# A change to a kernel

A Trainium2 kernel in raw Bass. Each change is traced through the code before it is run; then its result is given, and at the end why.

## The inputs

From the reference program:

~~~python
D_MODEL = 1024
BATCH = 1
SEQ = 512
DEPTH = 2
CHUNK = 64
SB_BLOCK = 128
EPS = 1e-6
GLA_HEADS = 4
GLA_HEAD_K = 64
GLA_HEAD_V = 128
GLA_DK = GLA_HEADS * GLA_HEAD_K
GLA_DV = GLA_HEADS * GLA_HEAD_V
GLA_GATE_RANK = 16
GLA_GATE_NORMALIZER = 16.0
SB_HEADS = 8
SB_HEAD_DIM = 64
SB_D = SB_HEADS * SB_HEAD_DIM
MIX_WIDTH = GLA_DV + SB_D
IN_WIDTH = 2 * GLA_DK + 2 * GLA_DV + GLA_GATE_RANK + 3 * SB_D
CONV_WIDTH = 31
D_FF = -(-8 * D_MODEL // (3 * 256)) * 256
N_EVEN = (DEPTH + 1) // 2
N_ODD = DEPTH // 2
N_MIXERS = 2
HEAD_DIM = 64
V_DIM = 2 * HEAD_DIM
N_HEADS = D_MODEL // V_DIM
QK_WIDTH = N_HEADS * 2 * HEAD_DIM
V_WIDTH = N_HEADS * V_DIM
ROT_DIM = HEAD_DIM // 4
ROPE_THETA = 500000.0
Q_BLOCK = 128
CONV_WIDTH_2 = 3
CONV_DIM = D_MODEL
D_FF_2 = 4 * D_MODEL
N_ATTN = (DEPTH + 1) // 2
N_CONV = DEPTH // 2
_drawn_inputs = setup_inputs
def setup_inputs(seed=0):
    out = dict(first_inputs(seed))
    for name, value in second_inputs(seed + 1).items():
        if name != "x":
            out[name + "_2"] = value
    return out
def setup_inputs(seed=0):
    import zlib
    import numpy as np
    out = dict(_drawn_inputs(seed))
    spreads = {}
    factors = {'hy_sb_q_norm': 4.013,
     'hy_sb_k_norm': 4.421,
     'attn_lambda_q2_2': 7.912,
     'attn_lambda_k2_2': 6.676,
     'attn_subln_g_2': 4.758,
     'norm_mixer_post_2': 3.661,
     'norm_mlp_pre_2': 3.684,
     'norm_mlp_post_2': 3.978,
     'attn_lambda_q1_2': 64.0,
     'attn_lambda_k1_2': 8.0}
    for name, (base, spread) in spreads.items():
        noise = np.random.default_rng([zlib.crc32(name.encode()), seed]).standard_normal(out[name].shape)
        drawn = base * np.exp(spread * noise) if base else spread * noise
        out[name] = __import__('jax').numpy.asarray(drawn.astype(out[name].dtype))
    for name, factor in factors.items():
        out[name] = (out[name] * factor).astype(out[name].dtype)
    return out
~~~

## The kernel

This version passes the check below. Parts that the changes do not touch are left out, as marked.

~~~python
from contextlib import ExitStack
import numpy as np
import concourse.bass as bass
from concourse import mybir
F32 = mybir.dt.float32
F32R = mybir.dt.float32r
ACT = mybir.ActivationFunctionType
ALU = mybir.AluOpType
AX = mybir.AxisListType
P = 128
T = 512
D = 1024
KB = D // P
# ... lines 14 to 16 left out
LN_EXP = "natural_log_exp_and_others"
# ... lines 18 to 30 left out
T_GK, T_GQ, T_GV, T_GR, T_SV, T_SB, T_WO = 0, 2, 4, 8, 12, 16, 32 - 8
# ... lines 32 to 35 left out
T_DV = T_FF1 + 68
T_DA = T_DV + 8
T_DO = T_DA + 16
T_MLP0 = T_DO + 8
T_SC = T_MLP0 + 64
# ... lines 41 to 60 left out
class Tile:
    def __init__(self, n, rounds=0):
        self.n, self.rounds = n, rounds
        self.slot = n % RING
    def plus(self, d):
        return Tile(self.n + d, self.rounds)
    @property
    def count(self):
        return self.rounds * RING + (self.n + 1)
    @property
    def loaded(self):
        return self.rounds * 16 + 16 * (self.n // RING + 1)
def build(nc, x_t, stream, w_glr, w_gate, vecs, consts, out_t):
    with ExitStack() as ctx:
# ... lines 75 to 78 left out
        ps = ctx.enter_context(nc.psum_tensor("ps", [P, 8, 512], F32))
        flat = ps[:].rearrange("p b c -> p (b c)")
        h = sb("h", [P, KB, T])
        xh, xl = sb("xh", [P, KB, T], F32R), sb("xl", [P, KB, T], F32R)
# ... lines 83 to 88 left out
        sq = sb("sq", [P, 2, T])
        acc = sb("acc", [P, T])
# ... lines 91 to 96 left out
        def cst(name, rows=slice(None), cols=None):
            a, n = _consts[name]
            return const[rows, a:a + (cols or n)]
# ... lines 100 to 113 left out
        A = {}
        hyb = ExitStack()
# ... lines 116 to 125 left out
        A.update(arena(tg=(2, T), ts=(2, T), tu=(2, T), th=(2, T)))
        A.update(arena(t1=(2, T), t2=(2, T), t3=(2, T), ub=(2, T + PAD), pr=(4, T), pa=(2, T), odd=(2, T),
                       dg=(2, TAPS_PE, P), wt=(2, TAPS_PE), cv=(KB, T), mu=(T,)))
        A.update(arena(dv=(TB, D), draw=(2, T), dsh=(2, T), dq=(2, 2, T), vh=(2, TB, P), ex=(2, 2, T),
                       da=(2, T), aT=(1280,), dot=(T,), nm=(2, 2), sm=(2, 2), rc=(2, 2),
                       r1=(2, 1)))
        A.update(arena(m=(KB, T), mr=(2, T), mh=(2, T), cb=(2, T), cc=(2, T), cx=(2, T), uc=(2, T + 2),
                       cy=(2, T)))
# ... lines 134 to 137 left out
        evac_done = sem("evac_done")
# ... lines 139 to 142 left out
        sq_ready, acc_ready = sem("sq_ready"), sem("acc_ready")
        sum_ready = sem("sum_ready")
# ... lines 145 to 151 left out
        S = {}
# ... lines 153 to 167 left out
            for n in ("silu", "hid"):
                s(f"ff{f}_{n}")
            s(f"mlp{f}_hid")
# ... lines 171 to 177 stand in the diff
        def _(sp):
            for name in CREDITED:
                sp.sem_inc(s(name), CREDIT)
# ... lines 181 to 202 left out
        def _(act):
            def split_hi(t):
# ... lines 205 to 207 left out
                act.wait_ge(loaded[a.slot], a.loaded)
                act.wait_ge(tile_done, t.count)
                act.activation(whi[:, a.slot], raw[:, a.slot], ACT.Copy).then_inc(whi_ready, 1)
            def square_block(name, k, src):
                if k < 2 and SUM[name]:
                    act.wait_ge(sum_ready, SUM[name])
                    act.wait_ge(acc_ready, ACC[name])
                elif k >= 2:
                    act.wait_ge(acc_ready, ACC[name] + k - 1)
                act.activation(sq[:, k % 2], src, ACT.Square).then_inc(sq_ready, 1)
            def pre_block(name, k):
                act.activation(xh[:, k], h[:, k], ACT.Copy, scale=col("pre", 8 * PRE[name] + k)).then_inc(xh_ready, 1)
                square_block(name, k, h[:, k])
            def inv_rms(name, n):
                act.preload_act_table_set(LN_EXP)
                act.wait_ge(sum_ready, SUM[name] + 1)
                if SUM[name]:
                    act.wait_ge(rrow_ready, SUM[name])
                act.activation(lnb[:], ps[:, 4], ACT.Ln, scale=1.0 / n, bias=EPS).then_inc(ln_ready, 1)
                act.wait_ge(ln_ready, SUM[name] + 1)
# ... lines 228 to 233 left out
            def down_tile(t, k, name):
                if name:
                    act.wait_ge(evac_done, t.count)
# ... lines 237 to 270 left out
            for j in range(4):
                act.wait_ge(evac_done, T_GR + j + 1)
# ... lines 273 to 292 left out
            def square_qk(p, c):
                t = Tile(T_SB + 2 * p + c)
                act.wait_ge(evac_done, t.count)
                act.activation(A["ssq"][:, c], A["sraw"][:, c], ACT.Square).then_inc(s("sb_sq"), 1)
                split_hi(t)
            def rms_qk(p, c):
                n = 2 * p + c
                act.wait_ge(s("sb_sum"), n + 1)
                act.wait_ge(s("grr_ready"), GLA_HEADS)
                if n:
                    act.wait_ge(s("sb_rr"), n)
                act.activation(lnb[:], ps[:, c], ACT.Ln, scale=1.0 / 64, bias=EPS).then_inc(s("sb_ln"), 1)
                act.wait_ge(s("sb_ln"), n + 1)
                if p:
                    act.wait_ge(s("sb_qn"), n - 1)
                act.activation(A["srr"][:, c], lnb[:], ACT.Exp, scale=-0.5,
                               bias=float(-np.log(8.0)) if c == 0 else 0.0).then_inc(s("sb_rr"), 1)
# ... lines 310 to 328 left out
                act.activation(yh[r, 4 + p], ps[r, b], ACT.Copy).then_inc(s("sb_yh"), 1)
            act.preload_act_table_set(LN_EXP)
            gla_rms(0)
            gla_rms(1)
# ... lines 333 to 340 stand in the diff
                act.activation(yh[:, hh], A["gv"][:, hh], ACT.Copy).then_inc(yh_ready, 1)
            act.wait_ge(y_ready, GLA_HEADS)
            for p in range(SB_PAIRS):
                soft_exp(p, 0)
# ... lines 345 to 355 left out
                if p < SB_PAIRS - 1:
                    rms_qk(p + 1, 0)
                    rms_qk(p + 1, 1)
# ... lines 359 to 362 left out
            def swiglu(f, t0, following):
                name = f"ff{f}"
                inv_rms(name, D)
                def up(g, i, q0):
                    for u in (0, 1):
                        tg = Tile(t0 + 2 * u, g * 6 + i)
                        act.wait_ge(evac_done, tg.count)
# ... lines 370 to 387 left out
            with act.Fori(0, 4) as i:
                act.preload_act_table_set("sigmoid_and_others")
                for u in (0, 1):
                    split_hi(Tile(T_PW1 + 2 * u, i))
                    t = Tile(T_PW1 + 2 * u + 1, i)
                    act.wait_ge(evac_done, t.count)
# ... lines 394 to 398 left out
                    for m in range(TAPS_POOL):
                        k = TAPS_PE + m
                        free = max(m - 4, 1) if m >= 4 else 0
                        act.wait_ge(s("cv_padd"), i * (2 * adds) + (u * adds + free) + CREDIT)
                        act.activation(A["pr"][:, (u * TAPS_POOL + m) % 4], A["ub"][:, u, k:k + T], ACT.Copy,
                                       scale=vec[:, bass.ds(i * (2 * TAPS) + (_cols["w_dw"] + u * TAPS + k), 1)])\
                           .then_inc(s("cv_prod"), 1)
            for k in range(KB):
                act.wait_ge(s("cen_ready"), k + 1)
                if k >= 2:
                    act.wait_ge(s("var_mm"), k - 1)
                else:
                    act.wait_ge(sum_ready, SUM["lnvar"])
                act.activation(sq[:, k % 2], A["cv"][:, k], ACT.Square).then_inc(s("cen_sq"), 1)
            inv_rms("lnvar", D)
# ... lines 414 to 424 left out
            act.preload_act_table_set(LN_EXP)
            for j in range(3):
# ... lines 427 to 429 left out
                split_hi(Tile(T_DV + j))
            inv_rms("da", D)
            inv_rms_col(2)
            for j in range(3, 8):
                split_hi(Tile(T_DV + j))
            def head_pair(i, before, fill):
# ... lines 436 to 442 left out
                def copy_T(e, u):
                    n, kv, at = 4 * e + u, (u + 1) * P, P * u * (u + 1) // 2
                    act.wait_ge(s("da_T"), i * 8 + (n + 1))
                    act.activation(A["aT"][:, at:at + kv], ps[:, 6, 0:kv], ACT.Copy).then_inc(s("da_aT"), 1)
                def out_square(e):
                    act.wait_ge(s("da_o"), i * 2 + (e + 1) + CREDIT)
                    act.activation(sq[:, 0], ps[:, 7], ACT.Square).then_inc(s("da_sq"), 1)
# ... lines 450 to 486 left out
            def to_m(t0, which, k0=0):
                for k in range(KB):
                    t = Tile(t0 + k)
                    act.wait_ge(evac_done, t.count)
# ... lines 491 to 495 left out
            def mlp(f, t0):
                name = f"mlp{f}"
                inv_rms(name, D)
                def up(g, i):
                    for j in range(4):
                        t = Tile(t0 + j, g * 4 + i)
                        act.wait_ge(evac_done, t.count)
# ... lines 503 to 529 left out
        def _(dve):
            def split_lo(t):
                if t.n + RING >= NT:
                    return
                a = t.plus(RING)
                dve.wait_ge(whi_ready, a.count)
                dve.tensor_tensor(wlo[:, a.slot], raw[:, a.slot], whi[:, a.slot].bitcast(F32), ALU.subtract)\
                   .then_inc(wlo_ready, 1)
# ... lines 538 to 541 left out
            def scaled(dst, t, bank):
                dve.wait_ge(tile_done, t.count)
                dve.tensor_tensor(dst, ps[:, bank], rrow[:], ALU.mult).then_inc(evac_done, 1)
            def post_norm(which):
                a = POST[which]
                following = {"da": "mlp0", "mlp0": "sc", "sc": "mlp1"}.get(which)
                dve.wait_ge(rrow_ready, SUM[which + "_post"] + 1)
# ... lines 549 to 575 left out
            for t in range(TB):
                last = dve.tensor_scalar(A["gk"][:, t], ps[:, t, 0:256], rcol[:, t:t + 1], None, ALU.mult)
                if t % 2:
                    last.then_inc(evac_done, 1)
            split_lo(Tile(0))
            split_lo(Tile(1))
            for j in range(2):
                dve.wait_ge(tile_done, T_GQ + j + 1)
                dve.scalar_tensor_tensor(A["gq"][:, j], ps[:, 2 + j], 64 ** -0.5, rrow[:], ALU.mult, ALU.mult)\
                   .then_inc(evac_done, 1)
                split_lo(Tile(T_GQ + j))
# ... lines 587 to 589 left out
            for n in range(T_GV, T_GR):
                split_lo(Tile(n))
            dve.wait_ge(tile_done, T_GR)
            for t in range(TB):
                dve.tensor_scalar(A["gv"][:, t], ps[:, t], rcol[:, t:t + 1], None, ALU.mult).then_inc(evac_done, 1)
# ... lines 595 to 597 left out
            for j in range(4):
                scaled(A["sr"][:, j], Tile(T_GR + j), j)
                split_lo(Tile(T_GR + j))
            dve.wait_ge(s("dec_ready"), 1)
            for n in range(8):
                if n % 2 == 0:
                    dve.wait_ge(s("upd_ready"), n // 2 + 1)
                for j in range(2):
                    u = 2 * (n // 2) + j
                    upd = ps[:, 4 + 2 * (n % 2) + u // 4, (u % 4) * P:(u % 4 + 1) * P]
                    if n == 0:
                        dve.tensor_copy(A["S"][:, n, j], upd).then_inc(s("state_ready"), 1)
                    else:
# ... lines 611 to 621 stand in the diff
                                         A["S"][:, 2 * hh:2 * hh + 2].rearrange("p a j v -> p (a j v)"), ALU.mult,
                                         ALU.mult).then_inc(s("gt_ready"), 1)
                dve.wait_ge(s("gt_ready"), hh + 1)
                dve.wait_ge(s("silu_r"), 4)
                dve.tensor_tensor(A["gv"][:, hh], A["gv"][:, hh], A["sr"][:, hh], ALU.mult).then_inc(s("gy_ready"), 1)
            def take(p, c):
                t = Tile(T_SB + 2 * p + c)
                scaled(A["sraw"][:, c], t, c)
                split_lo(t)
            def norm_qk(p, c):
                dve.wait_ge(s("sb_rr"), 2 * p + c + 1)
                dve.wait_ge(evac_done, T_SB + 2 * p + c + 1)
                dve.scalar_tensor_tensor(A["sqn"][:, c], A["sraw"][:, c], col("sbk" if c else "sbq"),
                                         A["srr"][:, c], ALU.mult, ALU.mult).then_inc(s("sb_qn"), 1)
# ... lines 636 to 648 left out
                   .then_inc(s("sb_yl"), 1)
            gla_out(0)
            gla_out(1)
# ... lines 652 to 659 stand in the diff
                dve.wait_ge(s("gy_ready"), hh + 1)
                dve.tensor_tensor(yl[:, hh], A["gv"][:, hh], yh[:, hh].bitcast(F32), ALU.subtract).then_inc(y_ready, 1)
            for p in range(SB_PAIRS):
# ... lines 663 to 668 left out
                if p < SB_PAIRS - 1:
                    take(p + 1, 1)
                    norm_qk(p + 1, 0)
                    norm_qk(p + 1, 1)
                out_lo(p, 0)
                out_lo(p, 1)
            def add_to_h(t, k, following, bias=None):
                dve.wait_ge(tile_done, t.count)
                if bias:
                    dve.scalar_tensor_tensor(h[:, k], ps[:, t.slot], col(bias, k), h[:, k], ALU.add, ALU.add)\
                       .then_inc(evac_done, 1)
                else:
                    dve.tensor_tensor(h[:, k], ps[:, t.slot], h[:, k], ALU.add).then_inc(evac_done, 1)
                if following:
                    dve.wait_ge(evac_done, t.count)
                    pre_lo(following, k)
                split_lo(t)
            for k in range(KB):
                add_to_h(Tile(T_WO + k), k, "ff0")
            def swiglu(f, t0, following):
                name = f"ff{f}"
                dve.wait_ge(rrow_ready, SUM[name] + 1)
                def up(g, i):
                    for u in (0, 1):
# ... lines 693 to 699 left out
                        dve.wait_ge(evac_done, tu.count)
# ... lines 701 to 703 left out
                        at = bass.ds(i * 2 + u, 1)
# ... lines 705 to 721 left out
            dve.wait_ge(rrow_ready, SUM["pw"] + 1)
# ... lines 723 to 725 left out
            def gated(i, u):
# ... lines 727 to 731 left out
                dve.wait_ge(evac_done, ta.count)
# ... lines 733 to 737 left out
            def own_taps(i, u):
                cvb, at = block_of(A["cv"], i * 2 + u), i * (2 * steps) + u * steps
                dve.wait_ge(s("pw_u"), i * 2 + (u + 1))
                for n in range(own):
# ... lines 742 to 750 left out
                    else:
                        dve.wait_ge(s("cv_chain"), at + (n - 1))
                        dve.scalar_tensor_tensor(chain, A["ub"][:, u, k:k + T], tap, chain, ALU.mult, ALU.add)\
                           .then_inc(s("cv_chain"), 1)
            def join_taps(i, u):
                cvb, at, done = block_of(A["cv"], i * 2 + u), i * (2 * steps) + u * steps, i * 2 + (u + 1)
                dve.wait_ge(s("cv_chain"), at + own)
# ... lines 758 to 761 left out
                dve.wait_ge(s("cv_chain"), at + steps)
# ... lines 763 to 782 left out
            dve.wait_ge(rrow_ready, SUM["lnvar"] + 1)
# ... lines 784 to 805 left out
            dve.wait_ge(rrow_ready, SUM["da"] + 1)
            dve.wait_ge(rcol_ready, 2)
            for r in range(2):
# ... lines 809 to 811 left out
                dve.wait_ge(tile_done, T_DV + 4 * r + 4)
                for t in range(TB):
                    dve.tensor_scalar(A["dv"][:, t, 512 * r:512 * r + 512], ps[:, 4 * r + t], rcol[:, t:t + 1], None,
                                      ALU.mult).then_inc(evac_done, 1)
                split_lo(Tile(T_DV + 4 * r + 3))
            swap = [d ^ 8 if d < 16 else d for d in range(32)]
            def rope(c, t, done, split=True):
                dve.wait_ge(tile_done, t.count)
                if not isinstance(done, int) or done > 2:
                    dve.wait_ge(s("da_qn"), done - 2 + CREDIT)
                dve.scalar_tensor_tensor(A["draw"][:, c], ps[:, c], 1.0 if c else 64 ** -0.5, rrow[:], ALU.mult,
                                         ALU.mult).then_inc(evac_done, 1)
                dve.wait_ge(s("lam_ready"), 1)
                dve.wait_ge(evac_done, t.count)
                dve.stream_shuffle(A["dsh"][:, c], A["draw"][:, c], swap).then_inc(s("da_sh"), 1)
                dve.wait_ge(s("da_sh"), done)
                dve.tensor_tensor(A["dsh"][:, c], A["dsh"][:, c], cst("sin"), ALU.mult).then_inc(s("da_shs"), 1)
                if split:
                    split_lo(t)
            def head_pair(i, before, fill):
# ... lines 832 to 836 left out
                def combine(e, u):
# ... lines 838 to 847 left out
                    dve.scalar_tensor_tensor(A["da"][:, p, 0:kv], A["ex"][:, p, 0, 0:kv], A["rc"][:, p, 0:1],
                                             acc[:, 0:kv], ALU.mult, ALU.add).then_inc(s("da_a"), 1)
# ... lines 850 to 886 left out
            def add_to_m(t, k):
                dve.wait_ge(tile_done, t.count)
                dve.tensor_tensor(A["m"][:, k] if isinstance(k, int) else A["m"][:, k].rearrange("p a t -> p (a t)"),
                                  ps[:, t.slot],
                                  A["m"][:, k] if isinstance(k, int) else A["m"][:, k].rearrange("p a t -> p (a t)"),
                                  ALU.add).then_inc(evac_done, 1)
                split_lo(t)
            def set_m(t, k):
                dve.wait_ge(tile_done, t.count)
                dve.tensor_copy(A["m"][:, k], ps[:, t.slot]).then_inc(evac_done, 1)
# ... lines 897 to 900 left out
            def mlp(f, t0):
# ... lines 902 to 904 left out
                dve.wait_ge(rrow_ready, SUM[name] + 1)
                def up(g, i):
                    for j in range(4):
                        t = Tile(t0 + j, g * 4 + i)
                        dve.wait_ge(tile_done, t.count)
                        dve.scalar_tensor_tensor(A["mr"][:, j % 2], ps[:, t.slot], 0.0, rrow[:], ALU.max, ALU.mult)\
                           .then_inc(evac_done, 1)
                        dve.wait_ge(evac_done, t.count)
# ... lines 913 to 917 left out
                        at = bass.ds(i * 4 + j, 1)
                        dve.tensor_tensor(yl[:, at].rearrange("p a t -> p (a t)"), A["mh"][:, j % 2],
                                          yh[:, at].rearrange("p a t -> p (a t)").bitcast(F32), ALU.subtract)\
                           .then_inc(y_ready, 1)
                        split_lo(t)
# ... lines 923 to 933 left out
                post_norm(name)
            mlp(0, T_MLP0)
            dve.memset(A["uc"][:, :, 0:2], 0.0).then_inc(s("sc_zero"), 1)
# ... lines 937 to 948 stand in the diff
                    dve.tensor_tensor(uc[:, 2:], A["cc"][:, u % 2], A["cx"][:, u % 2], ALU.mult).then_inc(s("sc_u"), 1)
                    for k in range(3):
                        dve.wait_ge(s("sc_u"), at + (k + 1))
                        w = vec[:, bass.ds(i * 12 + (_cols["conv_w"] + 3 * u + k), 1)]
                        if k == 0:
                            dve.tensor_scalar(cy, uc[:, 0:T], w, None, ALU.mult).then_inc(s("sc_u"), 1)
# ... lines 955 to 960 stand in the diff
                    dve.wait_ge(s("sc_y"), i * 4 + (u + 1))
                    yat = bass.ds(i * 4 + u, 1)
# ... lines 963 to 969 stand in the diff
            mlp(1, T_MLP1)
# ... lines 971 to 977 stand in the diff
                            pool.wait_ge(sum_ready, SUM[name])
                            pool.wait_ge(acc_ready, ACC[name])
                        pool.tensor_copy(acc[:], sq[:, 0]).then_inc(acc_ready, 1)
                    else:
                        pool.wait_ge(acc_ready, ACC[name] + k)
                        pool.tensor_tensor(acc[:], acc[:], sq[:, k % 2], ALU.add).then_inc(acc_ready, 1)
            sum_squares("hyb")
            for p in range(SB_PAIRS):
                if p == 0:
                    pool.wait_ge(evac_done, T_SB)
# ... lines 988 to 990 left out
                for hh in (0, 1):
                    pool.wait_ge(s("sb_sp"), 2 * p + hh + 1)
                    for r in (0, 512, 896, 1024):
                        last = pool.tensor_tensor(A["sp"][:, hh, r:r + P], A["sp"][:, hh, r:r + P], cst("mask_sb"),
# ... lines 995 to 1030 left out
            def stage(pair, e):
                if not isinstance(pair, int) or pair:
                    pool.wait_ge(s("da_o"), pair * 2 + (e - 1) + CREDIT)
                pool.wait_ge(evac_done, T_DA)
                pool.tensor_copy(A["vh"][:, e], A["dv"][:, :, bass.ds(pair * 256 + e * 128, P)])\
                    .then_inc(s("da_vh"), 1)
            def rotated(pair, e, c):
# ... lines 1038 to 1040 left out
                pool.wait_ge(evac_done, done + T_DA)
                pool.tensor_tensor(A["dq"][:, e, c], A["draw"][:, c], cst("cos"), ALU.mult).then_inc(s("da_rc"), 1)
# ... lines 1043 to 1060 left out
        def _(pe):
            def passes(out, t_hi, t_lo, a_hi, a_lo, first, last, stationary_is_weight=True):
                w = ((t_hi, a_hi), (t_hi, a_lo), (t_lo, a_hi))
                for n, (wt, ac) in enumerate(w):
                    lhs, rhs = (wt, ac) if stationary_is_weight else (ac, wt)
                    mm = pe.matmul(out, lhs, rhs, start=first and n == 0, stop=last and n == 2)
                return mm
            def tile(t, bank, hi, lo, ready=None, base=0, blocks=KB, free=None):
                pe.wait_ge(wlo_ready, t.count)
                if free is None:
                    if t.n >= RING:
                        pe.wait_ge(evac_done, t.count - RING)
                else:
                    pe.wait_ge(evac_done, free)
                w_h = whi[:, t.slot].rearrange("p (k n) -> p k n", k=KB)
                w_l = wlo[:, t.slot].rearrange("p (k n) -> p k n", k=KB)
                for k in range(blocks):
                    if ready is not None:
                        pe.wait_ge(ready, base + (k + 1))
                    mm = passes(ps[:, bank], w_h[:, k], w_l[:, k], hi[:, k], lo[:, k], k == 0, k == blocks - 1)
                mm.then_inc(tile_done, 1)
            def part(t, bank, hi, lo, blocks, free=None, ready=None, base=0):
                if blocks[0] == 0:
                    pe.wait_ge(wlo_ready, t.count)
                    if free is not None:
                        pe.wait_ge(evac_done, free)
                w_h = whi[:, t.slot].rearrange("p (k n) -> p k n", k=KB)
                w_l = wlo[:, t.slot].rearrange("p (k n) -> p k n", k=KB)
                for k in blocks:
                    if ready is not None:
                        pe.wait_ge(ready, base + (k + 1))
                    mm = passes(ps[:, bank], w_h[:, k], w_l[:, k], hi[:, k], lo[:, k], k == 0, k == KB - 1)
                if blocks[-1] == KB - 1:
                    mm.then_inc(tile_done, 1)
            def wide(t, j, rows, cols, bank=0):
                pe.wait_ge(wlo_ready, t.count)
                w_h = whi[:, t.slot].rearrange("p (k n) -> p k n", k=rows)
                w_l = wlo[:, t.slot].rearrange("p (k n) -> p k n", k=rows)
                for tb in range(TB):
                    tok = slice(tb * P, (tb + 1) * P)
                    for k in range(rows):
                        kk = j * rows + k
                        mm = passes(ps[:, bank + tb, 0:cols], w_h[:, k], w_l[:, k], xh[:, kk, tok], xl[:, kk, tok],
# ... lines 1104 to 1113 stand in the diff
                for tb in range(TB):
                    tok = slice(tb * P, (tb + 1) * P)
                    pe.matmul(ps[:, 5, tb:tb + 1], acc[:, tok], cst("ones", cols=1), start=True, stop=False)
                    mm = pe.matmul(ps[:, 5, tb:tb + 1], sq[:, 1, tok], cst("ones", cols=1), start=False, stop=True)
                mm.then_inc(colsum_ready, 1)
            def first_round(t0, hi, lo, hi_ready, ready, base):
                pe.wait_ge(wlo_ready, t0.plus(FIRST - 1).count)
                pe.wait_ge(evac_done, t0.count - 1)
                w_h = [whi[:, j].rearrange("p (k n) -> p k n", k=KB) for j in range(FIRST)]
                w_l = [wlo[:, j].rearrange("p (k n) -> p k n", k=KB) for j in range(FIRST)]
# ... lines 1124 to 1130 left out
                for k in range(1, KB):
                    pe.wait_ge(ready, base + (k + 1))
                    for j in range(FIRST):
                        mm = passes(ps[:, j], w_h[j][:, k], w_l[j][:, k], hi[:, k], lo[:, k], False, k == KB - 1)
                        if k == KB - 1:
                            mm.then_inc(tile_done, 1)
# ... lines 1137 to 1139 left out
            for k in range(KB):
                pe.wait_ge(x_ready, k + 1)
                mm = passes(ps[:, 6], g_h[:, k], g_l[:, k], xh[:, k], xl[:, k], k == 0, k == KB - 1)
            mm.then_inc(s("glr_done"), 1)
            pe.wait_ge(small_in[1], 16)
            col_sum("hyb")
            row_sum("hyb")
# ... lines 1147 to 1152 left out
            for tb in range(TB):
                mm = pe.matmul(ps[:, 6 + tb // 2, (tb % 2) * 256:(tb % 2 + 1) * 256], A["glr"][0:17, tb * P:(tb + 1) * P],
                               A["wg2"][0:17, :], start=True, stop=True)
            mm.then_inc(s("gate_x"), 1)
            pe.wait_ge(evac_done, T_GV)
# ... lines 1158 to 1165 left out
            for j in range(2):
                for tb in range(TB):
                    mm = pe.matmul(ps[:, 6, j * 8 + 2 * tb:j * 8 + 2 * tb + 2], A["la"][:, tb, j * P:(j + 1) * P],
                                   cst("chunk"), start=True, stop=True)
            mm.then_inc(s("suf_ready"), 1)
# ... lines 1171 to 1174 left out
            for tb in range(TB):
                for c in range(2):
                    tok = slice(64 * c, 64 * c + 64)
                    for j in range(2):
                        u = 2 * tb + j
                        for e in range(2):
                            hd = 2 * j + e
                            mm = pe.matmul(ps[64 * e:64 * e + 64, 4 + 2 * c + u // 4, (u % 4) * P:(u % 4 + 1) * P],
# ... lines 1183 to 1186 left out
            pe.wait_ge(evac_done, T_SV)
# ... lines 1188 to 1190 left out
            for hd in range(GLA_HEADS):
                j, r = hd // 2, slice(64 * (hd % 2), 64 * (hd % 2) + 64)
                for n in range(8):
                    tok = slice(n * 64, n * 64 + 64)
                    mm = pe.matmul(ps[:, 4 + hd, tok], A["S"][r, n, j], A["gq"][r, j, tok], start=True, stop=True)
                mm.then_inc(s("go_ready"), 1)
            for j in range(2, 4):
                wide(Tile(T_SV + j), j, 2, 512)
            def gla_sum(hd):
                pe.wait_ge(evac_done, T_SV + 1 + hd % 2)
# ... lines 1201 to 1206 left out
            def qk_part(p, c, blocks):
                if p and blocks[0] == 0:
                    pe.wait_ge(s("sb_ln"), 2 * p + c - 1)
                part(Tile(T_SB + 2 * p + c), c, xh, xl, blocks, free=T_SB + max(2 * p + c - 1, 0))
            def qk_sum(p, c):
                pe.wait_ge(s("sb_sq"), 2 * p + c + 1)
                pe.matmul(ps[:, c], cst("blk64"), A["ssq"][:, c], start=True, stop=True).then_inc(s("sb_sum"), 1)
            def scores(p, hh):
# ... lines 1215 to 1221 left out
                for kb in (0, 1, 3, 2):
                    a, w = start_of[kb], 512 - kb * P
                    mm = pe.matmul(flat[:, b * 512 + a:b * 512 + a + w], A["sqn"][r, 1, kb * P:(kb + 1) * P],
                                   A["sqn"][r, 0, kb * P:512], start=kb != 3, stop=True, skip_group_check=True)
                mm.then_inc(s("sb_z"), 1)
            def accumulate(p, hh):
# ... lines 1228 to 1230 left out
                for kb in range(TB):
# ... lines 1232 to 1238 left out
                    mm = pe.matmul(flat[:, a:a + P], cst_r("ident"), cst_r("neg_sb"), start=False, stop=True,
                                   skip_group_check=True)
                mm.then_inc(s("sb_acc"), 1)
            def values(p, hh):
# ... lines 1243 to 1245 left out
                for kb in range(TB):
                    a, w = start_of[kb], 512 - kb * P
                    mm = pe.matmul(ps[r, b, kb * P:512], A["vp"][:, kb, r], A["sl"][:, hh, a:a + w],
                                   start=kb == 0, stop=kb == TB - 1)
                mm.then_inc(s("sb_o"), 1)
            def between(p, c, blocks):
                if p < SB_PAIRS - 1:
                    qk_part(p + 1, c, blocks)
                else:
# ... lines 1255 to 1258 left out
                    part(Tile(T_WO + c), c, yh, yl, [k for k in blocks if k < KB - 1], free=T_WO)
            gla_sum(0)
            gla_sum(1)
            pe.wait_ge(evac_done, T_SB)
# ... lines 1263 to 1270 stand in the diff
                scores(p, 1)
                between(p, 0, range(KB))
                between(p, 1, range(0, 4))
# ... lines 1274 to 1291 left out
            def swiglu(f, t0, y0):
                name = f"ff{f}"
                tile(Tile(t0), 0, xh, xl, x_ready, 8 * PRE[name])
                row_sum(name)
                for j in range(1, RING):
                    tile(Tile(t0 + j), j, xh, xl)
# ... lines 1298 to 1310 left out
            def conv(i, u):
# ... lines 1312 to 1315 left out
                for k in range(TAPS_PE):
                    mm = pe.matmul(ps[:, 5 + u], A["dg"][:, u, k], A["ub"][:, u, k:k + T], start=k == 0,
                                   stop=k == TAPS_PE - 1)
                mm.then_inc(s("cv_pe"), 1)
# ... lines 1320 to 1334 left out
            pe.matmul(ps[:, 7], cst("ones"), A["mu"][:], start=True, stop=True).then_inc(s("mu_sum"), 1)
            for k in range(KB):
                pe.wait_ge(s("cen_sq"), k + 1)
                mm = pe.matmul(ps[:, 4], cst("ones"), sq[:, k % 2], start=k == 0, stop=k == KB - 1)
                if k < KB - 1:
                    mm.then_inc(s("var_mm"), 1)
            mm.then_inc(sum_ready, 1)
# ... lines 1342 to 1345 left out
            pe.wait_ge(evac_done, T_DV)
            for j in range(4):
                if j == 2:
                    pe.wait_ge(s("lam_p"), 1)
                    pe.matmul(ps[:, 6, 0:2], cst("ones"), lamt[:, 0], start=True, stop=True).then_inc(s("lam_s"), 1)
# ... lines 1351 to 1355 left out
            pe.wait_ge(rrow_ready, SUM["da"] + 1)
# ... lines 1357 to 1360 left out
            def head_pair(i, before, fill):
                def scores(e, u):
# ... lines 1363 to 1368 left out
                    for c in (0, 1):
# ... lines 1370 to 1372 left out
                        mm = pe.matmul(ps[:, b, kv - P:kv], cst_r("ident"), cst_r("neg_da"), start=False, stop=True,
                                       skip_group_check=True)
                    mm.then_inc(s("da_s"), 1)
                def transposes(e, u):
# ... lines 1377 to 1381 left out
                    for b in range(u + 1):
                        mm = pe.transpose(ps[:, 6, b * P:(b + 1) * P], A["da"][:, u % 2, b * P:(b + 1) * P], cst("ident"))
                    mm.then_inc(s("da_T"), 1)
                def values(e, u):
                    n, at = 4 * e + u, P * u * (u + 1) // 2
# ... lines 1387 to 1390 left out
                    for b in range(u + 1):
                        mm = pe.matmul(ps[:, 7, u * P:(u + 1) * P], A["vh"][:, e, b], A["aT"][:, at + b * P:at + b * P + P],
                                       start=b == 0, stop=b == u)
                    if u == 3:
                        mm.then_inc(s("da_o"), 1)
                def norm_sum(done):
                    pe.wait_ge(s("da_sq"), done)
                    pe.matmul(ps[:, 6], cst("ones"), sq[:, 0], start=True, stop=True).then_inc(s("da_sum"), 1)
                def between(e, c, blocks):
                    if fill:
                        part(Tile(T_DA + 4 + 2 * e + c, i), c, xh, xl, blocks, free=i * 4 + (T_DA + 4 + 2 * e + c - 1))
                    elif c == 0:
                        part(Tile(T_DO + e), e, yh, yl, [k for k in blocks if k < 6], free=T_DO, ready=y_ready,
# ... lines 1404 to 1424 left out
                if not fill:
                    pe.wait_ge(s("da_exp"), 2 * 4 * DA_HEADS + CREDIT)
                    for j in (2, 3):
                        part(Tile(T_DO + j), j, yh, yl, range(0, 6))
# ... lines 1429 to 1435 stand in the diff
            head_pair(3, True, False)
            for j in range(4):
                part(Tile(T_DO + j), j, yh, yl, range(6, 8), ready=y_ready, base=Y0["da"])
            for j in range(4, KB):
                tile(Tile(T_DO + j), j % RING, yh, yl)
            row_sum("da_post")
# ... lines 1442 to 1444 left out
            def mlp(f, t0, y0):
                name = f"mlp{f}"
                first_round(Tile(t0), xh, xl, xh_ready, x_ready, 8 * PRE[name])
                row_sum(name)
                tile(Tile(t0 + FIRST), FIRST, xh, xl)
                def up(t):
                    for j in range(RING):
                        tile(t.plus(j), j, xh, xl)
# ... lines 1453 to 1471 left out
def _narrow(w, k0, n):
    rows = w[k0:k0 + D, n * P:(n + 1) * P]
    if rows.shape[0] < D:
        rows = np.concatenate([rows, np.zeros((D - rows.shape[0], P), rows.dtype)])
    return rows.reshape(KB, P, P).transpose(1, 0, 2).reshape(P, D)
def _wide(w, j, rows, c0, cols):
    return w[j * rows * P:(j + 1) * rows * P, c0:c0 + cols].reshape(rows, P, cols).transpose(1, 0, 2).reshape(P, D)
def _stream(a):
# ... lines 1480 to 1482 left out
    tiles = [_wide(w, j, 4, 256, 256) for j in range(2)]
# ... lines 1484 to 1487 left out
    for p in range(4):
        tiles += [_narrow(sbw, 0, p), _narrow(sbw, 0, 4 + p)]
    tiles += [_narrow(a["hy_w_out"][0], 0, n) for n in range(KB)]
    def swiglu(f):
        out, at = [], 0
        for g in FF_GROUPS:
            for q in range(at, at + g):
                out += [_narrow(a["ffn_w_gate"][f], 0, q), _narrow(a["ffn_w_up"][f], 0, q)]
            rows = a["ffn_w_down"][f][at * P:(at + g) * P]
            out += [_narrow(rows, 0, n) for n in range(KB)]
            at += g
        return out
    tiles += swiglu(0)
    for j in range(KB):
        tiles += [_narrow(a["cv_w_pw1"][0], 0, j), _narrow(a["cv_w_pw1"][0], 0, KB + j)]
    tiles += [_narrow(a["cv_w_pw2"][0], 0, n) for n in range(KB)]
    tiles += swiglu(1)
    qkv = a["attn_w_qkv_2"][0]
    for r in range(2):
        tiles += [_wide(qkv, j, 2, 2048 + 512 * r, 512) for j in range(4)]
    for q in range(DA_HEADS):
        tiles += [_narrow(qkv, 0, q), _narrow(qkv, 0, KB + q)]
    tiles += [_narrow(a["attn_w_o_2"][0], 0, n) for n in range(KB)]
    def mlp(f):
        out = []
        for g in range(MLP_GROUPS):
            out += [_narrow(a["mlp_w_up_2"][f], 0, 8 * g + j) for j in range(8)]
            out += [_narrow(a["mlp_w_down_2"][f], g * D, n) for n in range(KB)]
# ... lines 1516 to 1522 stand in the diff
    return np.stack(tiles)
def _vectors(a):
    f = np.zeros((P, NVEC), a["x"].dtype)
    def put(name, v, at=0):
        cols = np.asarray(v).reshape(-1, P).T
        f[:, _cols[name] + at:_cols[name] + at + cols.shape[1]] = cols
    for n, v in enumerate((a["mix_norm"][0], a["ffn_norm"][0], a["mix_norm"][1], a["ffn_norm"][1],
# ... lines 1530 to 1532 left out
    for n, v in enumerate((a["norm_mixer_post_2"][0], a["norm_mlp_post_2"][0], a["norm_mixer_post_2"][1],
# ... lines 1534 to 1547 left out
    for n, v in enumerate(("q1", "k1", "q2", "k2")):
        f[:64, _cols["lam"] + n] = a[f"attn_lambda_{v}_2"][0]
    return f
def _constants():
    f = np.zeros((P, NCONST), np.float32)
    p, c = np.arange(P)[:, None], np.arange(P)[None, :]
    def put(name, v):
        at, n = _consts[name]
# ... lines 1556 to 1595 left out
~~~

## The check

Each version is built for the chip and then run in the instruction-level simulator with its race detector on. The run must end, and the outputs must be finite and agree with the reference within bounds. A version can fail by a data race, a semaphore race, a deadlock, NaN or inf, wrong values, a read of memory that it has not written, or a refusal by the build. The simulator fills memory that was never written with NaN and refuses most reads of bytes that still belong to an earlier tile.

## Change 1, to the kernel above

~~~diff
--- before.py
+++ after.py
@@ -171,7 +171,12 @@
         block = ctx.enter_context(nc.Block())
         SUM = {"hyb": 0, "ff0": 1, "pw": 2, "lnvar": 3, "ff1": 4, "da": 5, "da_post": 6, "mlp0": 7, "mlp0_post": 8,
                "sc": 9, "sc_post": 10, "mlp1": 11, "mlp1_post": 12}
-        ACC = {n: (q - (q > 3)) * (KB - 1) for n, q in SUM.items() if n != "lnvar"}
+        BY_PE = ("hyb", "da_post", "mlp0_post", "sc_post", "mlp1_post")
+        ACC, at = {}, 0
+        for n in SUM:
+            if n != "lnvar":
+                ACC[n] = at
+                at += KB - (n in BY_PE)
         PRE = {"hyb": 0, "ff0": 1, "pw": 2, "ff1": 3, "da": 4, "mlp0": 5, "sc": 6, "mlp1": 7}
         POST = {"da": 0, "mlp0": 1, "sc": 2, "mlp1": 3}
         @block.sync
@@ -333,8 +338,8 @@
             square_qk(0, 0)
             gla_rms(2)
             gla_rms(3)
+            rms_qk(0, 0)
             square_qk(0, 1)
-            rms_qk(0, 0)
             rms_qk(0, 1)
             for hh in range(GLA_HEADS):
                 act.wait_ge(s("gy_ready"), hh + 1)
@@ -611,11 +616,12 @@
                         dve.wait_ge(s("state_ready"), 2 * (n - 1) + j + 1)
                         dve.scalar_tensor_tensor(A["S"][:, n, j], A["S"][:, n - 1, j], A["dec"][:, j, n:n + 1], upd,
                                                  ALU.mult, ALU.add).then_inc(s("state_ready"), 1)
-            for n in range(T_SV, T_SB):
+            for n in range(T_SV, T_SB - 1):
                 split_lo(Tile(n))
             dve.wait_ge(tile_done, T_SB)
             for t in (2, 3, 0, 1):
                 dve.tensor_scalar(A["sv"][:, t], ps[:, t], rcol[:, t:t + 1], None, ALU.mult).then_inc(evac_done, 1)
+            split_lo(Tile(T_SB - 1))
             def gla_out(hh):
                 dve.wait_ge(s("grr_ready"), hh + 1)
                 dve.scalar_tensor_tensor(A["gv"][:, hh], ps[:, 4 + hh], col("gla"),
@@ -652,8 +658,8 @@
             take(0, 0)
             gla_out(2)
             gla_out(3)
+            norm_qk(0, 0)
             take(0, 1)
-            norm_qk(0, 0)
             norm_qk(0, 1)
             for hh in range(GLA_HEADS):
                 dve.wait_ge(yh_ready, hh + 1)
@@ -937,12 +943,12 @@
             dve.wait_ge(rrow_ready, SUM["sc"] + 1)
             with dve.Fori(0, 2) as i:
                 for u in range(4):
-                    for c, dst in enumerate(("cb", "cc", "cx")):
-                        t = Tile(T_SC + 3 * u + c, i * 3)
-                        scaled(A[dst][:, u % 2], t, t.slot)
-                        if c < 2:
-                            split_lo(t)
-                    dve.wait_ge(evac_done, t.count)
+                    tc, tx, tb = (Tile(T_SC + 3 * u + c, i * 3) for c in range(3))
+                    scaled(A["cc"][:, u % 2], tc, tc.slot)
+                    split_lo(tc)
+                    scaled(A["cx"][:, u % 2], tx, tx.slot)
+                    split_lo(tx)
+                    dve.wait_ge(evac_done, tx.count)
                     dve.wait_ge(s("sc_zero"), 1)
                     uc, cy = A["uc"][:, u % 2], A["cy"][:, u % 2]
                     at = i * 16 + 4 * u
@@ -955,6 +961,8 @@
                         else:
                             dve.scalar_tensor_tensor(cy, uc[:, k:k + T], w, cy, ALU.mult, ALU.add)\
                                .then_inc(s("sc_u"), 1)
+                    scaled(A["cb"][:, u % 2], tb, tb.slot)
+                    dve.wait_ge(evac_done, tb.count)
                     dve.wait_ge(s("sc_u"), at + 4)
                     dve.tensor_tensor(cy, cy, A["cb"][:, u % 2], ALU.mult).then_inc(s("sc_y"), 1)
                     dve.wait_ge(yh_ready, i * 4 + (Y0["sc"] + u + 1))
@@ -963,7 +971,7 @@
                     dve.tensor_tensor(yl[:, yat].rearrange("p a t -> p (a t)"), cy,
                                       yh[:, yat].rearrange("p a t -> p (a t)").bitcast(F32), ALU.subtract)\
                        .then_inc(y_ready, 1)
-                    split_lo(t)
+                    split_lo(tb)
             for k in range(KB):
                 set_m(Tile(T_SCO + k), k)
             post_norm("sc")
@@ -971,7 +979,7 @@
         @block.gpsimd
         def _(pool):
             def sum_squares(name):
-                for k in range(KB - 1):
+                for k in range(KB - (name in BY_PE)):
                     pool.wait_ge(sq_ready, (SUM[name] - (SUM[name] > 3)) * KB + k + 1)
                     if k == 0:
                         if SUM[name]:
@@ -1104,10 +1112,15 @@
                                     kk == 0, kk == KB - 1, stationary_is_weight=False)
                 mm.then_inc(tile_done, 1)
             def row_sum(name):
-                pe.wait_ge(acc_ready, ACC[name] + KB - 1)
-                pe.matmul(ps[:, 4], cst("ones"), acc[:], start=True, stop=False)
-                pe.wait_ge(sq_ready, (SUM[name] - (SUM[name] > 3) + 1) * KB)
-                pe.matmul(ps[:, 4], cst("ones"), sq[:, 1], start=False, stop=True).then_inc(sum_ready, 1)
+                if name in BY_PE:
+                    pe.wait_ge(acc_ready, ACC[name] + KB - 1)
+                    pe.matmul(ps[:, 4], cst("ones"), acc[:], start=True, stop=False)
+                    pe.wait_ge(sq_ready, (SUM[name] - (SUM[name] > 3) + 1) * KB)
+                    mm = pe.matmul(ps[:, 4], cst("ones"), sq[:, 1], start=False, stop=True)
+                else:
+                    pe.wait_ge(acc_ready, ACC[name] + KB)
+                    mm = pe.matmul(ps[:, 4], cst("ones"), acc[:], start=True, stop=True)
+                mm.then_inc(sum_ready, 1)
             def col_sum(name):
                 pe.wait_ge(acc_ready, ACC[name] + KB - 1)
                 pe.wait_ge(sq_ready, (SUM[name] - (SUM[name] > 3) + 1) * KB)
@@ -1263,8 +1276,9 @@
             qk_part(0, 0, range(KB))
             gla_sum(2)
             gla_sum(3)
-            qk_part(0, 1, range(KB))
+            qk_part(0, 1, range(0, 4))
             qk_sum(0, 0)
+            qk_part(0, 1, range(4, 8))
             qk_sum(0, 1)
             for p in range(SB_PAIRS):
                 scores(p, 0)
@@ -1429,7 +1443,7 @@
                         if j == 2:
                             norm_sum(DA_HEADS)
             for n in range(4):
-                tile(Tile(T_DA + n), n % 2, xh, xl, free=T_DA + n - 1)
+                tile(Tile(T_DA + n), n % 2, xh, xl, free=T_DV + 4 if n < 2 else T_DA + n - 1)
             head_pair(0, False, True)
             with pe.Fori(1, 3) as i:
                 head_pair(i, True, True)
@@ -1516,7 +1530,7 @@
         return out
     tiles += mlp(0)
     for j in range(KB):
-        tiles += [_narrow(a["conv_w_in_2"][0], 0, c * KB + j) for c in range(3)]
+        tiles += [_narrow(a["conv_w_in_2"][0], 0, c * KB + j) for c in (1, 2, 0)]
     tiles += [_narrow(a["conv_w_out_2"][0], 0, n) for n in range(KB)]
     tiles += mlp(1)
     assert len(tiles) == NT
~~~

### Trace

1. Inventory of the hunks, in order.
   - ACC: cumulative bases, 7 adds for names in `BY_PE`, 8 for the rest.
   - ACT: `rms_qk(0, 0)` moves ahead of `square_qk(0, 1)`.
   - DVE: `split_lo(Tile(T_SB - 1))` moves behind the `sv` evacuation.
   - DVE: `norm_qk(0, 0)` moves ahead of `take(0, 1)`.
   - DVE short conv: tiles are taken as `tc, tx, tb`, and `cb` is evacuated after the taps.
   - Pool: `sum_squares` runs 7 or 8 trips.
   - PE: `row_sum` gets two forms (bank 4, `acc`, `sq[:, 1]`). `col_sum` is unchanged.
   - PE: `qk_part(0, 1)` is split around `qk_sum(0, 0)`.
   - PE: `free` for the first two T_DA tiles becomes `T_DV + 4`.
   - Host: `conv_w_in_2` chunks come in order `(1, 2, 0)`.

2. ACC numbers. SUM lists its names in index order, so the bases are hyb 0, ff0 7, pw 15, ff1 23, da 31, da_post 39, mlp0 46, mlp0_post 54, sc 61, sc_post 69, mlp1 76, mlp1_post 84. Pool makes 7 increments for hyb, 8 for ff0, pw, ff1 and da, then 7 for da_post. These match the bases. `square_block` with k >= 2 waits `ACC[name] + k - 1`, meaning block k-2 has been added, which frees `sq[:, k % 2]`. That remains right for k = 2, 5 and 7.

3. Could ACT overwrite `sq[:, 1]` under Pool's new eighth read? For k < 2 ACT waits `acc_ready, ACC[name]`, which includes the previous eighth add. The first two lnvar squares wait `sum_ready, SUM["lnvar"]` = 3 instead of `acc_ready`. The third increment comes from `row_sum("pw")`, which first waited `ACC["pw"] + KB` = 23, so Pool's read is ordered before it. `sq_ready` keeps eight per norm, so its formula still holds.

4. `row_sum` for a name outside `BY_PE`: `pe.wait_ge(acc_ready, ACC[name] + KB)`, then one matmul of `acc` with start and stop. `acc` holds blocks 0 to 7, so the sum is complete. For BY_PE names, `acc` holds 0 to 6 and `sq[:, 1]` adds block 7. Both forms give each block once.

5. `col_sum` still does `pe.wait_ge(acc_ready, ACC[name] + KB - 1)`, then matmuls `acc[:, tok]` with `stop=False` and `sq[:, 1, tok]` with `start=False`. For hyb that is 7 blocks plus block 7, correct. Is it used for another name? ACT runs `inv_rms_col(2)` directly after `inv_rms("da", D)`. DVE waits `rcol_ready, 2` before scaling `dv` by `rcol[:, t:t + 1]`. A second column sum, for "da", is therefore needed, and the only printed producer of `colsum_ready` is `col_sum`. Its call is among left-out PE lines, which the hunks do not alter.

6. "da" is not in `BY_PE`, so Pool's eighth trip, k = 7, adds `sq[:, 1]` into `acc`. `acc_ready` then goes from 38 to 39. `col_sum("da")` waits for 38 and for `sq_ready` of all eight squares, then adds `sq[:, 1]` again. With the eighth add done, the bank-5 total is blocks 0 to 6 plus block 7 twice over, nine block terms for eight.

7. Is that also a race? The wait at 38 does not order Pool's in-place eighth write of `acc`. If `col_sum("da")` precedes `row_sum("da")`, PE's read and Pool's write are unordered. If `row_sum("da")` precedes it on PE, the wait for 39 orders the add, and only the double count remains. The PE order is not printed. For da, ACT does `inv_rms` before the column form and DVE waits `rrow_ready` before `rcol_ready`. For hyb, PE does `col_sum` before `row_sum`, and DVE uses `rcol` for `gk` before `rrow` for `gq`. Consumer order thus points to row first for da, though it does not prove it.

8. Does the double count survive to the output? The mean square gains about one eighth, so `rcol` falls about 6 percent, and `dv` with it. The per-head output norm (`da_sq`, `norm_sum`) cancels a common factor. It does not cancel the part that varies by token: block 7's share differs from token to token, on the order of a percent in `rcol`. The values mix tokens, so an error of some tenths of a percent remains. The kernel carries hi/lo split matmuls throughout, which points to a bound far tighter than that, though the bound is not printed.

9. The early q/k path. PE issues blocks 0 to 3 of tile T_SB+1 in bank 1, then `qk_sum(0, 0)` in bank 0, then blocks 4 to 7. The Trainium skill's PSUM page confines a `first_mm` clear to its own bank, so bank 1's open group survives. `qk_sum` waits `sb_sq` 1, which follows `evac_done` T_SB+1 from `take(0, 0)`, whose tile PE has already finished. ACT's `rms_qk(0, 0)` needs `sb_sum` 1 and `grr_ready` 4, both issued earlier. DVE's `norm_qk(0, 0)` needs `sb_rr` 1, and `take(0, 1)` then needs PE's later blocks and, for its `split_lo`, the `split_hi` in ACT's `square_qk(0, 1)`. No cycle forms. `lnb` is protected for c = 1 by `wait_ge(s("sb_rr"), n)`.

10. The moved `split_lo(Tile(15))`, with T_SB = 16: with RING 4, it produces tile 19, after 16 to 18 and before 20 from `take(0, 0)`. The order of `wlo_ready` increments is unchanged. The `sv` evacuation needs tile 15, whose low half was made four tiles before, so there is no deadlock.

11. Short conv. The host order gives chunks 1, 2, 0, that is cc, cx, cb, and DVE reads them as tc, tx, tb. At i = 0, u = 0 these are T_SC, +1, +2; at i = 1, u = 3 they are T_SC+9 to +11 plus 12. Evacuations and `split_lo` calls keep tile order. The tap product reads `cc` and `cx` after `evac_done, tx.count`; the final multiply reads `cb` after `tb.count` and `sc_u` at+4. PE can fill tb's bank because tiles four back were evacuated. For re-use of `cb[u % 2]`, DVE has already waited on the earlier `sc_y` before the `yl` write.

12. `free=T_DV + 4` for T_DA and T_DA+1: the first four `dv` evacuations read banks 0 to 3, so banks 0 and 1 are free, while the second four read banks 4 to 7. Weight readiness still comes from `wlo_ready, t.count`. For n = 2, `T_DA + 1` covers the evacuation of bank 0.

13. Weighing. The reorderings close. The fault is `col_sum("da")`, left at seven blocks plus `sq[:, 1]` while Pool now adds all eight. The double count holds on any schedule where the eighth add lands. An unordered access to `acc` arises only if the column sum comes first on PE, and the consumers point the other way. The forecast is finite but wrong attention values, with a race on `acc` the main alternative.

Verdict before the run: it gives wrong values (chance of passing: 5 in 100).

### Result

The version failed with a data race.

~~~text
RaceCondition: Single-core race (core 0)
READ(acc) without proper synchronization with prior op WRITE(acc) which is Pool instruction #177, but this READ is only synchronized with Pool instructions through #176.
Prior Instruction I-6300 :  PL TensorTensor wait:S[acc_ready]>=38 out=[dt.float32@acc_set:[[512, 128], [1, 512]]] in=[dt.float32@acc_set:[[512, 128], [1, 512]], dt.float32@sq_set+512:[[1024, 128], [1, 512]]] op=AluOpType.add  update:S[acc_ready]++1
Current Instruction I-11041 :  PE Matmult wait:S[sq_ready]>=40 out=[dt.float32@ps_set+2560:[[4096, 128], [1, 1]]] in=[dt.float32@const_set+640:[[2178, 128], [1, 1]], dt.float32@acc_set:[[512, 128], [1, 128]]] start_tensor_calc=True stop_tensor_calc=False tile_size=(128, 128) tile_position=(0, 0) 
~~~

## Trying a fix

Steps 6 and 7 found it. The message's `acc_ready>=38` is 31 + 7, `sq_ready>=40` is 5 * 8, and `ps_set+2560` is bank 5. The unwaited `sq_set+512` add shows `row_sum("da")` was not ahead. `col_sum` needs `row_sum`'s two forms; `hyb` keeps the old one.

~~~diff
--- before.py
+++ after.py
@@ -1123,10 +1123,13 @@
                 mm.then_inc(sum_ready, 1)
             def col_sum(name):
-                pe.wait_ge(acc_ready, ACC[name] + KB - 1)
-                pe.wait_ge(sq_ready, (SUM[name] - (SUM[name] > 3) + 1) * KB)
+                by_pe = name in BY_PE
+                pe.wait_ge(acc_ready, ACC[name] + KB - by_pe)
+                if by_pe:
+                    pe.wait_ge(sq_ready, (SUM[name] - (SUM[name] > 3) + 1) * KB)
                 for tb in range(TB):
                     tok = slice(tb * P, (tb + 1) * P)
-                    pe.matmul(ps[:, 5, tb:tb + 1], acc[:, tok], cst("ones", cols=1), start=True, stop=False)
-                    mm = pe.matmul(ps[:, 5, tb:tb + 1], sq[:, 1, tok], cst("ones", cols=1), start=False, stop=True)
+                    mm = pe.matmul(ps[:, 5, tb:tb + 1], acc[:, tok], cst("ones", cols=1), start=True, stop=not by_pe)
+                    if by_pe:
+                        mm = pe.matmul(ps[:, 5, tb:tb + 1], sq[:, 1, tok], cst("ones", cols=1), start=False, stop=True)
                 mm.then_inc(colsum_ready, 1)
             def first_round(t0, hi, lo, hi_ready, ready, base):
~~~

For `da` the column sum now waits for `acc_ready` 39, so the eighth add is ordered before the read, and block 7 enters once. Pool reaches 39 from squares alone, so the later wait closes no cycle, and `colsum_ready` keeps its count. `hyb` is unchanged. The remaining risk is a second fault behind this one, in left-out lines that share `acc` or in the reordered short conv and q/k path, whose printed waits appear to close. Chance of passing: 87 in 100.

The patched version passed the check.

The run confirms that the race on `acc` is gone, and the check found no second fault behind it; the patched version was not run on a chip. The patch cures the fault and keeps Pool's eighth add, and `col_sum("da")` now waits for that add. No run tested the other hunks alone. The forecast's "from squares alone" is too narrow: trip 0 for `da` also waits for `sum_ready` 5, which the sum of `ff1` supplies earlier.

## Why change 1 failed

A read and a write of the same bytes on different engines must be ordered one way or the other, in-place adds included. Before the change the seventh add was the last write, so the same wait covered it. In the failing version the same two counts, `acc_ready` 38 and `sq_ready` 40, released both the eighth add and the column sum's read, and neither waited for the other.

The deciding rule comes from the message; the Trainium skill's architecture page calls unsynchronised access to the same memory a real hazard. A chip could be harmed: the sum holds block 7 once or twice, depending on timing.

The trace in hindsight. Step 7 named the unordered access but then turned the wrong way with "Consumer order thus points to row first for da", and step 13 ranked wrong values first. That took PE to issue the sums in the order in which ACT and DVE consume them. Nothing printed forces it: the two sums go to different banks and raise different semaphores. The only printed pair of calls is `col_sum("hyb")` followed by `row_sum("hyb")`, the order that leaves the read uncovered.

Step 13's "The double count holds on any schedule where the eighth add lands" is also false. With the column sum first, a read ahead of the add gives the right eight blocks, so the double count is itself a matter of timing. The size estimate of step 8 was not tested by a run. The patched version has neither the race nor the double count.

To carry over. When a producer gains a last in-place write for some names, recount the wait of every reader of that buffer, not just the one edited; if a wait falls one short, treat the unordered access as the first failure unless an earlier wait on the reader's engine covers the write, or the write itself waits for the read.
